# A change to a kernel

A Trainium2 kernel in raw Bass. Each change is traced through the code before it is run; then its result is given, and at the end why.

## The inputs

From the reference program:

~~~python
D_MODEL = 1024
BATCH = 1
SEQ = 256
DEPTH = 1
DEC_BATCH = 8
DEC_SEQ = 1
PAST_LEN = 2048
PAGE_SIZE = 128
HEAD_DIM = 64
D_RWKV = D_MODEL
N_HEADS = D_RWKV // HEAD_DIM
D_DECAY_LORA = 64
D_AAA_LORA = 64
D_GATE_LORA = 128
GN_EPS = 64e-5
D_CONV = D_MODEL
CONV_WIDTH = 31
LN_EPS = 1e-5
N_EXPERTS = 64
N_GROUPS = 8
TOPK_GROUPS = 4
TOP_K = 8
D_EXPERT = 256
D_SHARED = 256
ROUTED_SCALE = 2.5
MOE_BLOCK = 256
RMS_EPS = 1e-6
O_R = 0
O_K = O_R + D_RWKV
O_V = O_K + D_RWKV
O_W = O_V + D_RWKV
O_A = O_W + D_DECAY_LORA
O_G = O_A + D_AAA_LORA
C_RWKV = O_G + D_GATE_LORA
O_GLU = C_RWKV
O_MIX = O_GLU + 2 * D_CONV
C_IN = O_MIX + 2 * D_MODEL
kernel_name = 'rwkv7_conformer_conv_moe_hybrid_step'
~~~

The reference program's inputs, by name, type and shape:

~~~text
x_prompt: float32 [1, 256, 1024]
x_sample: float32 [8, 1, 1024]
state_wkv: float32 [1, 8, 16, 64, 64]
state_shift: float32 [1, 8, 1024]
state_conv: float32 [1, 8, 30, 1024]
norm1_g: float32 [1, 1024]
w_in: float32 [1, 1024, 7424]
mu_shift: float32 [1, 3328]
w0: float32 [1, 1024]
w_decay_up: float32 [1, 64, 1024]
a0: float32 [1, 1024]
a_up: float32 [1, 64, 1024]
g_up: float32 [1, 128, 1024]
k_k: float32 [1, 1024]
k_a: float32 [1, 1024]
r_k: float32 [1, 16, 64]
gn_g: float32 [1, 1024]
gn_b: float32 [1, 1024]
conv_w: float32 [1, 31, 1024]
conv_b: float32 [1, 1024]
cln_g: float32 [1, 1024]
cln_b: float32 [1, 1024]
w_out: float32 [1, 1024, 1024]
norm2_g: float32 [1, 1024]
w_router: float32 [1, 1024, 64]
e_bias: float32 [1, 64]
w_gate: float32 [1, 64, 1024, 256]
w_up: float32 [1, 64, 1024, 256]
w_down: float32 [1, 64, 256, 1024]
ws_gate: float32 [1, 1024, 256]
ws_up: float32 [1, 1024, 256]
ws_down: float32 [1, 256, 1024]
normf_g: float32 [1024]
~~~

## The kernel

This version passes the check below. Parts that the changes do not touch are left out, as marked.

~~~python
import numpy as np
from contextlib import ExitStack
import concourse.bass as bass
from concourse import mybir
F32 = mybir.dt.float32
U32 = mybir.dt.uint32
I32 = mybir.dt.int32
ALU = mybir.AluOpType
ACT = mybir.ActivationFunctionType
AX = mybir.AxisListType
D = 1024
NP = 256
NS = 8
NT = NP + NS
NCOL = NP + 2 * NS
KT = D // 128
NG = 4
CH = 64
# ... lines 19 to 21 left out
NE, FE = 64, 256
SLOTS = 64
MAXPASS = (NT + SLOTS - 1) // SLOTS
# ... lines 25 to 44 left out
def constants():
# ... lines 46 to 63 left out
    parts['slot'] = np.tile(np.arange(SLOTS * MAXPASS)[None, :], (128, 1))
# ... lines 65 to 78 left out
CONST_ARRAY, CONST_OFF = constants()
NCONST = CONST_ARRAY.shape[1]
def layer_step(nc, A, out, stop=9):
    ctx = ExitStack()
    with ctx:
        def sb(name, shape, dt=F32):
            return ctx.enter_context(nc.sbuf_tensor(name, shape, dt))
        def sem(name):
            return ctx.enter_context(nc.semaphore(name))
# ... lines 88 to 90 left out
            def take(self, *dims):
                n = int(np.prod(dims))
                ap = self.base[:, self.at:self.at + n]
                self.at += n
                assert self.at <= self.end, (self.at, self.end)
                names = 'abcd'[:len(dims)]
                if len(dims) > 1:
                    ap = ap.rearrange(f"p ({' '.join(names)}) -> p {' '.join(names)}",
                                      **{names[i]: dims[i] for i in range(len(dims))})
                return ap
# ... lines 101 to 104 left out
        K = {k: const[:, a:b] for k, (a, b) in CONST_OFF.items()}
        ident = K['ident']
        xrow0 = keep.at
        xrow = keep.take(3, D)
# ... lines 109 to 115 left out
        F = Arena(big, front0, TOTAL)
        C = F.take(KT, NCOL)
        GB = F.take(KT, NCOL)
# ... lines 119 to 133 left out
        GA = F.take(2, NCOL)
# ... lines 135 to 156 left out
        SM = F.take(16, CH)
        SMT = F.take(16, CH)
# ... lines 159 to 170 left out
        junk, shiftrows, convrows = flat(SMT), flat(AR), flat(X1)
# ... lines 172 to 178 left out
        qd = [nc.dram_tensor(f"qd{g}", (48, 256), F32).ap() for g in range(NG)]
        od = [nc.dram_tensor(f"od{g}", (128, 16), F32).ap() for g in range(NG)]
        ps = [ctx.enter_context(nc.psum_tensor(f"bank{i}", [128, 512], F32)) for i in range(8)]
        ZP, B = ps[0:2], ps[2:8]
        names = """
          small_in consts_in x_in vec_in lora_in wout_in hx_in sst_in qv_in os_in dve_chain act_chain xn_ready
          xt_mm xt_ready vec_mm vec_ready xstd_ready zt_mm z_free_dve z_free_act zs_ready lora_ready lora_mm
          lora_free sq_ready ss_mm root_ready dec_ready plain_ready dg_ready a_mm lmask_ready
# ... lines 187 to 193 stand in the diff
        scr_in = sem("scr_in")
        globals_ = locals()
        block = ctx.enter_context(nc.Block())
        def counted(eng):
            cnt = {}
            def note(ins, name):
                cnt[name] = cnt.get(name, 0) + 1
                ins.then_inc(S[name], 1)
            def link(ins, name):
                note(ins, name)
                eng.wait_ge(S[name], cnt[name])
            return note, link
        def settle(eng):
            eng.sem_inc(S['passed'], 1)
        def wait(eng, name, k):
            if k > 0:
                eng.wait_ge(S[name], k)
# ... lines 211 to 225 left out
        PASS = NE * SLOTS
        xg = nc.dram_tensor("xg", (NT, D), F32).ap()
        yrows = nc.dram_tensor("yrows", (MAXPASS * PASS, D), F32).ap()
        NSLOT = 4
        NXE, NYE, NIX = 3, 2, 8
        ring0 = TOTAL - NSLOT * 3 * 2048
        assert P2.at <= ring0, (P2.at, ring0)
        E = Arena(big, front0, ring0)
        x2p = E.take(3, D)
# ... lines 235 to 243 stand in the diff
        m8b = E.take(3, 8)
        den = E.take(3)
        gate = E.take(3, NE)
        posm = E.take(3, NE)
        cntf, cnti = E.take(1), E.take(1).bitcast(I32)
# ... lines 249 to 256 stand in the diff
        idxu = E.take(8).bitcast(U32)
        rowsu = E.take(8).bitcast(U32)
        noslot = E.take(8)
        xe = [E.take(D) for _ in range(NXE)]
        ye = [E.take(D) for _ in range(NYE)]
        slot_w = []
        for i in range(NSLOT):
            W_ = Arena(big, ring0 + i * 6144, ring0 + (i + 1) * 6144)
            slot_w.append((W_.take(2, KT, FE), W_.take(2, D)))
        back = big[:, ring0:ring0 + 24 * D].rearrange("p (t j d) -> p t j d", t=3, j=8)
        ps_idx, ps_x, ps_gu, ps_ht, ps_y = ps[0], (ps[1], ps[2]), (ps[3], ps[4]), ps[5], (ps[6], ps[7])
        xe1, ye1, oh1 = xe[0], ye[0], OH[0][:, :, 0:SLOTS]
        xeT1 = xeT[0].rearrange("p k n -> p (k n)")[:, 0:KT * SLOTS].rearrange("p (k n) -> p k n", k=KT)
        hid1 = hid[0][:, 0:2 * SLOTS]
        hT1 = hT[0].rearrange("p j n -> p (j n)")[:, 0:2 * SLOTS].rearrange("p (j n) -> p j n", j=2)
        for n in """wgu_in wd_in""".split():
            for i in range(NSLOT):
                S[f'{n}{i}'] = sem(f'{n}{i}')
        for i in range(NXE):
# ... lines 276 to 286 stand in the diff
            S[n] = sem(n)
        def load_item(sp, part, slot, src):
            if part < 2:
                dst, ap = slot_w[slot][0][:, part], src.rearrange("(p k) f -> p k f", k=KT)
            else:
                dst, ap = slot_w[slot][1], src.rearrange("(j p) d -> p j d", p=128)
            sp.dma_start(dst, ap).then_inc(S[('wgu_in', 'wgu_in', 'wd_in')[part] + str(slot)], 16)
        def expert_w(part, e):
            name = ('w_gate', 'w_up', 'w_down')[part]
            if isinstance(e, int):
# ... lines 297 to 305 stand in the diff
            for part, n in enumerate(('ws_gate', 'ws_up', 'ws_down')):
                load_item(sp, part, NSLOT - 1, A[n][0])
            for e in range(3):
                for part in range(3):
                    load_item(sp, part, e, expert_w(part, e))
            sp.wait_ge(S['h2_ready'], 6)
            sp.dma_start(wr, A['w_router'][0].rearrange("(p k) e -> p k e", k=KT)).then_inc(S['wr_in'], 16)
            sp.dma_start(ebias, A['e_bias'][0:1, :].partition_broadcast(128)).then_inc(S['wr_in'], 16)
            sp.wait_ge(S['x2_ready'], 3)
            sp.dma_start(grow, A['normf_g'].rearrange("(a d) -> a d", a=1).partition_broadcast(128)) \
              .then_inc(S['grow_in'], 16)
            sp.dma_start(xg[0:NP, :].rearrange("(t p) d -> p t d", p=128), x2p[:, 0:2, :]).then_inc(S['x2_out'], 16)
            sp.dma_start(xg[NP:NT, :], x2p[0:NS, 2, :]).then_inc(S['x2_out'], 16)
# ... lines 319 to 331 left out
            sp.wait_ge(S['cnt_ready'], 1)
            count = sp.value_load(cnti[0:1, 0:1])
            for c in range(1, MAXPASS):
                with sp.If(count > SLOTS * c):
                    if c == 1:
                        sp.wait_ge(S['yx_mm'], NPAIR)
                    with sp.Fori(0, NE) as e:
                        n = (c - 1) * NE + e
                        if c == 1:
                            with sp.If(e > 0):
                                sp.wait_ge(S['ov_pe'], 4 * n)
                                settle(sp)
                        else:
                            sp.wait_ge(S['ov_pe'], 4 * n)
                        for part, name in enumerate(('w_gate', 'w_up', 'w_down')):
                            ap = expert_w(part, e)
                            ap = (ap.rearrange("(p k) f -> p k f", k=KT) if part < 2
# ... lines 349 to 359 stand in the diff
            for t in range(3):
                r = tile_rows(t)
                pe.wait_ge(S['x2_ready'], t + 1)
                for k in range(KT):
                    ins = nc.tensor.transpose(B[2 * t + k // 4][:, 128 * (k % 4):128 * (k % 4) + r],
                                              x2p[0:r, t, 128 * k:128 * k + 128], ident[0:r, 0:r])
                    if k % 4 == 3:
                        note(ins, 'x2t_mm')
            pe.wait_ge(S['x2t_ready'], 6)
            pe.wait_ge(S['wr_in'], 32)
            for t in range(3):
                r = tile_rows(t)
                for k in range(KT):
                    ins = mm(B[5][0:r, 64 * t:64 * t + 64], x2T[:, k, 128 * t:128 * t + r], wr[:, k, :],
                             k == 0, k == KT - 1)
            note(ins, 'rt_mm')
# ... lines 376 to 394 left out
            for n, (t, h) in enumerate((t, h) for t in range(3) for h in range(2)):
                r = tile_rows(t)
                bank = ps[(4, 5, 6, 1, 2, 3)[n]]
                for j in range(2):
                    ins = mm(bank[0:r, :], hsh[:, j, 128 * t:128 * t + r], sw[1][:, j, 512 * h:512 * h + 512],
# ... lines 400 to 403 left out
            def lists(n, col, oh):
                for t in range(3):
                    r = tile_rows(t)
                    ins = mm(ps_idx[0:n, col:col + 1], oh[0:r, t, :], K['token'][0:r, t:t + 1], t == 0, t == 2)
                return ins
            def index(q):
                pe.wait_ge(S['oh_ready'], q + 1)
                wait(pe, 'idx_ready', 2 * q)
# ... lines 412 to 417 stand in the diff
                        ins = nc.tensor.transpose(ps_x[h][:, 128 * (k % 4):128 * (k % 4) + 128],
                                                  xe[q % NXE][:, 128 * k:128 * k + 128], ident)
                    note(ins, 'xtr_mm')
            def gate_up(q, k0, k1):
                if k0 == 0:
                    pe.wait_ge(S['xet_ready'], 2 * q + 2)
                    wait(pe, 'hid_ready', q - 1)
                    for e in (2 * q, 2 * q + 1):
                        pe.wait_ge(S[f'wgu_in{e % NSLOT}'], 32 * filled(e))
                bank = ps_gu[q % 2]
                for k in range(k0, k1):
                    for x in range(2):
                        lo = SLOTS * x
                        ins = mm(bank[lo:lo + SLOTS, :].rearrange("p (a f) -> p a f", a=2),
                                 xeT[q % 2][:, k, lo:lo + SLOTS], slot_w[(2 * q + x) % NSLOT][0][:, :, k, :],
                                 k == 0, k == KT - 1)
                if k1 == KT:
                    note(ins, 'h_mm')
            def turn_hidden(q):
                pe.wait_ge(S['hid_ready'], q + 1)
                wait(pe, 'ht_ready', q)
                for j in range(2):
                    ins = nc.tensor.transpose(ps_ht[:, 128 * j:128 * j + 128], hid[q % 2][:, 128 * j:128 * j + 128],
                                              ident)
                note(ins, 'htr_mm')
            def down(q):
                pe.wait_ge(S['ht_ready'], q + 1)
                wait(pe, 'ye_act', q)
                wait(pe, 'ye_dve', q)
                for e in (2 * q, 2 * q + 1):
                    pe.wait_ge(S[f'wd_in{e % NSLOT}'], 16 * filled(e))
                for h in range(2):
                    for j in range(2):
                        for x in range(2):
                            lo = SLOTS * x
                            ins = mm(ps_y[h][lo:lo + SLOTS, :], hT[q % 2][:, j, lo:lo + SLOTS],
                                     slot_w[(2 * q + x) % NSLOT][1][:, j, 512 * h:512 * h + 512], j == 0, j == 1)
                note(ins, 'yx_mm')
# ... lines 456 to 476 stand in the diff
                        pe.wait_ge(S['ye_act'], NPAIR)
                        pe.wait_ge(S['ye_dve'], NPAIR)
                    with pe.Fori(0, NE) as e:
                        n = (c - 1) * NE + e + 1
                        pe.wait_ge(S['ov_dve'], 5 * n - 4)
                        lists(SLOTS, 0, oh1).then_inc(S['ov_pe'], 1)
                        pe.wait_ge(S['ov_gath'], 16 * n)
                        settle(pe)
                        for k in range(KT):
                            ins = nc.tensor.transpose(ps_x[0][:, SLOTS * k:SLOTS * k + SLOTS],
                                                      xe1[0:SLOTS, 128 * k:128 * k + 128], ident[0:SLOTS, 0:SLOTS])
                        ins.then_inc(S['ov_pe'], 1)
                        pe.wait_ge(S['ov_act'], 3 * n - 2)
                        pe.wait_ge(S['ov_w'], 48 * n)
                        for part in range(2):
                            for j in range(2):
                                cc = SLOTS * (2 * part + j)
                                for k in range(KT):
                                    ins = mm(ps_gu[0][:, cc:cc + SLOTS],
                                             slot_w[0][0][:, part, k, 128 * j:128 * j + 128],
                                             xeT1[:, k, :], k == 0, k == KT - 1)
                        ins.then_inc(S['ov_pe'], 1)
                        pe.wait_ge(S['ov_dve'], 5 * n - 1)
                        for h in range(2):
                            for j in range(2):
# ... lines 502 to 507 stand in the diff
                act.wait_ge(S['h2_ready'], 2 * t + 2)
                link(fn(ye[1][0:r, :], xrow[0:r, t, :], ACT.Square, accum_out=stat[0:r, 9 + t:10 + t]), 'act_chain')
                note(fn(stat[0:r, 12 + t:13 + t], stat[0:r, 9 + t:10 + t], ACT.Sqrt, scale=1.0 / D,
                        bias=K['rms_eps'][0:r, :]), 'h2std_ready')
            for t in range(3):
                r = tile_rows(t)
                for h in range(2):
                    act.wait_ge(S['x2t_mm'], 2 * t + h + 1)
                    note(fn(x2T[:, 4 * h:4 * h + 4, 128 * t:128 * t + r],
                            B[2 * t + h][:, :].rearrange("p (k c) -> p k c", k=4)[:, :, 0:r], ACT.Copy), 'x2t_ready')
            act.wait_ge(S['rt_mm'], 1)
            act.wait_ge(S['sc_ready'], 1)
            for t in range(3):
                r = tile_rows(t)
                note(fn(sc[0:r, t, :], B[5][0:r, 64 * t:64 * t + 64], ACT.Sigmoid), 'sc_ready2')
            for j in range(2):
                act.wait_ge(S['shg_mm'], 2 * j + 1)
                note(fn(sgs[:, j, :], ps[j][:, 0:NT], ACT.Sigmoid), 'shs_ready')
            def turned(q):
                for h in range(2):
                    act.wait_ge(S['xtr_mm'], 2 * q + h + 1)
                    if h == 0:
                        wait(act, 'h_mm', q - 1)
                    note(fn(xeT[q % 2][:, 4 * h:4 * h + 4, :].rearrange("p k n -> p (k n)"), ps_x[h][:, :], ACT.Copy),
                         'xet_ready')
            def sigma(q):
                act.wait_ge(S['h_mm'], q + 1)
                wait(act, 'htr_mm', q - 1)
                note(fn(hid[q % 2], ps_gu[q % 2][:, 0:FE], ACT.Sigmoid), 'sig_ready')
            def hidden_turned(q):
                act.wait_ge(S['htr_mm'], q + 1)
                wait(act, 'yx_mm', q - 1)
# ... lines 540 to 560 stand in the diff
                        for b in range(NYE):
                            act.wait_ge(S[f'y_out{b}'], y_stores(b))
                    with act.Fori(0, NE) as e:
                        n = (c - 1) * NE + e + 1
                        act.wait_ge(S['ov_pe'], 4 * n - 2)
                        fn(xeT1.rearrange("p k n -> p (k n)"), ps_x[0][:, 0:KT * SLOTS], ACT.Copy) \
                            .then_inc(S['ov_act'], 1)
                        act.wait_ge(S['ov_pe'], 4 * n - 1)
                        fn(hid1, ps_gu[0][:, 0:2 * SLOTS], ACT.Sigmoid).then_inc(S['ov_act'], 1)
                        act.wait_ge(S['ov_pe'], 4 * n)
                        fn(ye1[0:SLOTS, 0:512], ps_y[0][0:SLOTS, :], ACT.Copy).then_inc(S['ov_act'], 1)
                        act.wait_ge(S['ov_act'], 3 * n)
                        act.wait_ge(S['ov_dve'], 5 * n)
                        act.dma_start(yrows[bass.ds(e * SLOTS + PASS * c, SLOTS), :], ye1[0:SLOTS, :]) \
                            .then_inc(S['ov_out'], 16)
                        act.wait_ge(S['ov_out'], 16 * n)
            for n, t in enumerate(TAIL):
                r = tile_rows(t)
                act.wait_ge(S['sum_ready'], n + 1)
# ... lines 580 to 582 left out
        def moe_dve(dve, note, link, v):
            M, AD = ALU.mult, ALU.add
            chain = 'dve_chain'
            dve.wait_ge(S['wo_mm'], 1)
# ... lines 587 to 594 left out
            dve.wait_ge(S['grow_in'], 16)
            dve.wait_ge(S['h2_ready'], 6)
            for t in range(3):
                r = tile_rows(t)
                dve.wait_ge(S['h2std_ready'], t + 1)
# ... lines 600 to 604 left out
            dve.wait_ge(S['wr_in'], 32)
            dve.wait_ge(S['sc_ready2'], 3)
# ... lines 607 to 643 left out
            link(v.tensor_copy(cnti, cntf), 'cnt_ready')
            def onehot(q):
                wait(dve, 'idx_mm', q - 1)
# ... lines 647 to 650 left out
            def fetch_rows(q):
                c = slice(q % NIX, q % NIX + 1)
                dve.wait_ge(S['idx_mm'], q + 1)
                if q >= NIX:
                    dve.wait_ge(S[f'gath{(q - NIX) % NXE}'], 16 * ((q - NIX) // NXE + 1))
                    dve.wait_ge(S[f'y_out{q % NYE}'], 16 * ((q - NIX) // NYE + 1))
                note(v.tensor_scalar(idxu[:, c], ps_idx[:, c], float(NOROW), None, AD), 'idx_ready')
                link(v.tensor_scalar(noslot[:, c], ps_idx[:, c], 0.0, float(NOROW), ALU.is_equal, M), chain)
                note(v.tensor_scalar(rowsu[:, c], noslot[:, c], K['slot_row'], float(2 * SLOTS * q), AD, AD),
                     'idx_ready')
            onehot(0)
            onehot(1)
            for j in range(2):
                dve.wait_ge(S['shs_ready'], j + 1)
                link(v.tensor_tensor(sgs[:, j, :], sgs[:, j, :], ps[j][:, 0:NT], M), chain)
                dve.wait_ge(S['shg_mm'], 2 * j + 2)
                note(v.tensor_tensor(hsh[:, j, :], sgs[:, j, :], ps[2 + j][:, 0:NT], M), 'shh_ready')
            for n, (t, h) in enumerate((t, h) for t in range(3) for h in range(2)):
                r = tile_rows(t)
                dve.wait_ge(S['shd_mm'], n + 1)
                x = xrow[0:r, t, 512 * h:512 * h + 512]
# ... lines 672 to 691 stand in the diff
            fetch_rows(2)
            pair(0)
            for t in range(3):
                link(v.tensor_scalar(code[:, t, :], K['slot'][:, 0:NE], float(SLOTS), 1.0, M, AD), chain)
            link(v.tensor_tensor(code, code, posm, AD), chain)
            for c in range(1, MAXPASS):
                link(v.tensor_scalar(sc, posm, float(SLOTS * c), float(PASS - SLOTS), ALU.is_ge, M), chain)
                link(v.tensor_tensor(code, code, sc, AD), chain)
            link(v.tensor_tensor(code, code, MK, M), chain)
            for t in range(3):
                link(v.max(out=code8[:, t, :], in_=code[:, t, :]), chain)
                link(v.tensor_tensor(E8, code[:, t, :].unsqueeze(1).broadcast_to([128, 8, NE]),
                                     code8[:, t, :].unsqueeze(2).broadcast_to([128, 8, NE]), ALU.is_equal), chain)
# ... lines 705 to 715 stand in the diff
                        for b in range(NXE):
                            dve.wait_ge(S[f'gath{b}'], 16 * len(range(b, NPAIR, NXE)))
                        for b in range(NYE):
                            dve.wait_ge(S[f'y_out{b}'], y_stores(b))
                    with dve.Fori(0, NE) as e:
                        n = (c - 1) * NE + e + 1
                        v.tensor_tensor(oh1, K['slot'][:, SLOTS * c:SLOTS * c + SLOTS].unsqueeze(1)
                                        .broadcast_to([128, 3, SLOTS]),
                                        posm[:, :, bass.ds(e, 1)].broadcast_to([128, 3, SLOTS]),
                                        ALU.is_equal).then_inc(S['ov_dve'], 1)
                        dve.wait_ge(S['ov_pe'], 4 * n - 3)
                        v.tensor_scalar(idxu[0:SLOTS, 0:1], ps_idx[0:SLOTS, 0:1], float(NOROW), None, AD) \
                            .then_inc(S['ov_dve'], 1)
                        dve.wait_ge(S['ov_act'], 3 * n - 1)
                        v.tensor_tensor(hid1, hid1, ps_gu[0][:, 0:2 * SLOTS], M).then_inc(S['ov_dve'], 1)
                        dve.wait_ge(S['ov_dve'], 5 * n - 2)
                        v.tensor_tensor(hT1.rearrange("p j n -> p (j n)"), hid1, ps_gu[0][:, 2 * SLOTS:4 * SLOTS], M) \
                            .then_inc(S['ov_dve'], 1)
# ... lines 734 to 758 stand in the diff
                                        in_offset=bass.IndirectOffsetOnAxis(ap=idxu[0:n, col:col + 1], axis=0),
                                        bounds_check=NT - 1, oob_is_err=False) \
                    .then_inc(S[sem_name], 16)
            pool.wait_ge(S['h2_ready'], 6)
            for x in xe:
# ... lines 764 to 776 stand in the diff
                    pool.wait_ge(S['ye_act'], q + 1)
                    pool.wait_ge(S['ye_dve'], q + 1)
                    pool.indirect_dma_start(out=yrows[0:PASS, :],
                                            out_offset=bass.IndirectOffsetOnAxis(ap=rowsu[:, c:c + 1], axis=0),
                                            in_=ye[q % NYE], in_offset=None, bounds_check=PASS - 1, oob_is_err=False) \
                        .then_inc(S[f'y_out{q % NYE}'], 16)
# ... lines 783 to 790 stand in the diff
                        with pool.Fori(0, NE) as e:
                            n = (c - 1) * NE + e + 1
# ... lines 793 to 813 stand in the diff
            sp.dma_start(xrow[:, 0:2, :], A['x_prompt'][0].rearrange("(t p) d -> p t d", p=128)) \
              .then_inc(S['x_in'], 16)
            sp.dma_start(xrow[0:NS, 2, :], A['x_sample'][:, 0, :]).then_inc(S['small_in'], 16)
            sp.dma_start(shiftrows[0:NS, :], A['state_shift'][0]).then_inc(S['small_in'], 16)
            sp.dma_start(grow, A['norm1_g'][0:1, :].partition_broadcast(128)).then_inc(S['small_in'], 16)
            n = 0
            for v in VECS:
# ... lines 821 to 834 left out
            def sample_vectors(g):
                sp.wait_ge(S['tr_free'], 8 * g + 2)
                sp.dma_start(qd[g], QR[0:48, :]).then_inc(S['qv_sent'], 16)
                sp.wait_ge(S['qv_sent'], 16 * (g + 1))
# ... lines 839 to 843 left out
            def after_sample_step(g):
                sp.wait_ge(S['os_ready'], g + 1)
                sp.dma_start(od[g], OS).then_inc(S['od_out'], 16)
                sp.wait_ge(S['od_out'], 16 * (g + 1))
                sp.dma_start(OR[0:NS, :], od[g].rearrange("(s p) n -> s (p n)", s=NS)).then_inc(S['os_in'], 16)
            def after_group(g):
                for s in range(NS):
                    sp.dma_start(state_rows(out['wkv_s'], s, g),
                                 SM[16 * s:16 * s + 16].rearrange("p a b -> p (a b)")).then_inc(S['samp_out'], 16)
# ... lines 853 to 856 left out
                if g + 1 < NG:
                    sp.wait_ge(S['samp_out'], 16 * NS * (g + 1))
# ... lines 859 to 888 left out
            sp.wait_ge(S['samp_out'], 16 * NS * NG)
# ... lines 890 to 895 left out
            sp.dma_start(hrow_x[0:NS, 2, :], A['x_sample'][:, 0, :]).then_inc(S['hx_in'], 16)
            moe_sp(sp)
        @block.tensor
        def _(pe):
            note, link = counted(pe)
            def mm(out_, lhsT, rhs, start=True, stop=True):
                return nc.tensor.matmul(out_, lhsT=lhsT, rhs=rhs, start=start, stop=stop)
# ... lines 903 to 939 left out
            def rkv_of_next(g, step):
                if g + 1 < NG:
                    at, end = 3 * step, 3 * step + 3
                    while at < end:
                        k0 = at % KT
                        k1 = min(KT, k0 + end - at)
# ... lines 946 to 955 left out
            for g in range(NG):
                z0 = 2 + NZ * g
                def ring_bank():
                    i = ring[0]
                    ring[0] += 1
                    wait(pe, 'tr_free', i - 2)
                    return B[(1, 4, 5)[i % 3]]
                wait(pe, 'gd_ready', g)
                wait(pe, 'gstd_ready', 2 * g)
# ... lines 965 to 976 left out
                wait(pe, 'ma_ready', g)
# ... lines 978 to 1128 left out
            for k in range(KT):
                pe.wait_ge(S['merged_ready'], k + 1)
# ... lines 1131 to 1139 left out
        def _(act):
# ... lines 1141 to 1187 left out
            for g in range(NG):
# ... lines 1189 to 1208 left out
                def gate_tile(i):
                    act.wait_ge(S['zt_mm'], z0 + i + 1)
                    dst = GA[:, i - 10, :] if i < 12 else GB[:, 2 * g + i - 12, :]
# ... lines 1212 to 1215 left out
                def copy_samples():
                    b = from_ring()
                    wait(act, 'qv_sent', 16 * g)
# ... lines 1219 to 1225 left out
                def copy_new_conv():
                    b = from_ring()
                    wait(act, 'conv_out', 32 * g)
# ... lines 1229 to 1254 left out
                wait(act, 'state_out', 32 * g)
# ... lines 1256 to 1277 left out
        def _(dve):
# ... lines 1279 to 1310 left out
            for g in range(NG):
# ... lines 1312 to 1322 left out
                for p in range(2):
# ... lines 1324 to 1326 left out
                    if p == 0:
                        wait(dve, 'tr_free', 8 * g)
                        wait(dve, 'tapm', (2 * CW - 1) * g)
# ... lines 1330 to 1339 left out
                dve.wait_ge(S['prep_act'], 2 * g + 2)
# ... lines 1341 to 1358 left out
                def taps():
                    for w in range(CW):
# ... lines 1361 to 1364 left out
                        else:
                            dve.wait_ge(S['tap'], CW * g + w)
                            note(v.scalar_tensor_tensor(out=acc, in0=u, scalar=cw, in1=acc, op0=M, op1=AD), 'tap')
                        yield
                tap = taps()
# ... lines 1370 to 1392 left out
                for i, m in enumerate(LEVELS):
                    some_taps(1)
                    dve.wait_ge(S['y_mm'], 5 * g + i + 1)
                    wait(dve, 'tt_mm', 5 * g + i)
# ... lines 1397 to 1403 left out
                qk = lambda q: QV[:, q, :].unsqueeze(1).broadcast_to([128, 16, CH])
                row = lambda x: x.unsqueeze(2).broadcast_to([128, 16, CH])
                def sample_part(c):
                    if c == 0:
                        dve.wait_ge(S['qv_in'], 16 * 5 * (g + 1))
                        dve.wait_ge(S['sst_in'], 16 * 8 * (g + 1))
                        link(v.tensor_tensor(SMT, SM, qk(4), M), chain)
                        link(v.tensor_reduce(SA, SMT, AX.X, AD), chain)
                        link(v.tensor_tensor(SM, SM, qk(1), M), chain)
                    elif c == 1:
                        link(v.tensor_tensor(SMT, row(SA), qk(5), M), chain)
# ... lines 1415 to 1421 stand in the diff
                wait(dve, 's_mm', NCH * g)
                wait(dve, 'o_mm', NCH * g)
                wait(dve, 'tr_free', 8 * g)
                note(v.memset(S_st[0], 0.0), 'state_zero')
                dve.wait_ge(S['state_zero'], g + 1)
                for c in range(NCH):
                    n = NCH * g + c
# ... lines 1429 to 1468 left out
                dve.wait_ge(S['tap'], CW * (g + 1))
# ... lines 1470 to 1496 left out
                link(v.tensor_tensor(MA[:, k, :], MA[:, k, :], CD[:, k, :], AD), 'merged_ready')
            moe_dve(dve, note, link, v)
        @block.gpsimd
        def _(pool):
            note, link = counted(pool)
            gp = nc.gpsimd
            pool.wait_ge(S['xn_ready'], 3)
            pool.dma_start(out['shift_p'][0], xrow[127:128, 1, :]).then_inc(S['shift_out'], 16)
            pool.dma_start(out['shift_s'][0], xrow[0:NS, 2, :]).then_inc(S['shift_out'], 16)
# ... lines 1506 to 1529 left out
            for g in range(NG):
# ... lines 1531 to 1536 left out
                for i in range(NPAIR // NG):
                    r = 2 * SLOTS * (NPAIR // NG * g + i)
                    pool.dma_start(yrows[r:r + 2 * SLOTS, :], const[:, 0:D]).then_inc(S['yrows_in'], 16)
# ... lines 1540 to 1559 left out
~~~

## The check

Each version is built for the chip and then run in the instruction-level simulator with its race detector on. The run must end, and the outputs must be finite and agree with the reference within bounds. A version can fail by a data race, a semaphore race, a deadlock, NaN or inf, wrong values, a read of memory that it has not written, or a refusal by the build. The simulator fills memory that was never written with NaN and refuses most reads of bytes that still belong to an earlier tile. The race detector takes semaphore waits and drains, with what follows from them, as order. Queue order serves between TensorE's matmuls and transposes, except in the row-tile case below; on another engine it does not order a compute instruction's write after an earlier compute instruction's read, whatever the distance. It also counts as data races, when nothing orders them, two engines on one PSUM bank and 32-partition quadrant, reads included; two matmuls from different row tiles of one tiling mode into one bank and quadrant; and two Pool instructions in which different Q7 cores both read or both write the same 16 partitions, the cores being counted from each operand's start partition. A wait on an engine's compute instruction covers its earlier compute instructions. Most reads of SBUF or PSUM bytes last written under another tensor's name are refused, padding included.

## Change 1, to the kernel above

~~~diff
--- before.py
+++ after.py
@@ -187,7 +187,7 @@
           tr_mm tr_free y_mm y_ready t_mm tt_mm t_ready tt_ready zq_mm zq_ready u_mm ust_ready o_mm o_ready s_mm
           s_ready state_zero state_out qs_ready os_ready conv_out samp_out tapm gm_mm gd_ready gsq_ready gv_mm gstd_ready
           bo_in bo_mm ma_ready shift_out zero_ready c_ready cm_mm cd_ready csq_ready cv_mm cstd_ready cs_sig cn_ready
-          merged_ready wo_mm prep_act qv_sent tap sm_ready xe_zero od_out
+          merged_ready wo_mm prep_act qv_sent tap xe_zero od_out
         """.split()
         S = {n: sem(n) for n in names}
         win_in = [sem(f"win_in{i}") for i in range(NW)]
@@ -235,9 +235,13 @@
         x2T = E.take(KT, NT)
         hsh = E.take(2, NT)
         sgs = E.take(2, NT)
+        GT = [x[:, j, :] for x in (hsh, sgs) for j in range(2)]
         wr = E.take(KT, NE)
         ebias = E.take(NE)
-        sc, bi, bm, rp, MK = (E.take(3, NE) for _ in range(5))
+        sc, rp, MK = (E.take(3, NE) for _ in range(3))
+        bibm = E.take(6 * NE)
+        bi, bm = (bibm[:, 3 * NE * i:3 * NE * i + 3 * NE].rearrange("p (t e) -> p t e", t=3) for i in range(2))
+        OHg = bibm.rearrange("p (t x n) -> p t x n", t=3, x=2)
         m8 = E.take(24, 8)
         gs, gm, gpen = (E.take(3, 8) for _ in range(3))
         G1, G2 = E.take(3, 8, 8), E.take(3, 8, 8)
@@ -249,8 +253,12 @@
         OH = [E.take(3, 2 * SLOTS) for _ in range(2)]
         code, code8, gate8 = E.take(3, NE), E.take(3, 8), E.take(3, 8)
         rowf, rowu = E.take(3, 8), E.take(3, 8).bitcast(U32)
+        gate8e, gate8l, rowl = E.take(3, 8), E.take(3, 8), E.take(3, 8).bitcast(U32)
         E8 = E.take(8, NE)
         NPAIR = NE // 2
+        NLATE = 4
+        FIRST = NPAIR - NLATE
+        early = [x2p[:, i, :] for i in range(3)]
         xeT = [E.take(KT, 2 * SLOTS) for _ in range(2)]
         hid = [E.take(FE) for _ in range(2)]
         hT = [E.take(2, 2 * SLOTS) for _ in range(2)]
@@ -276,11 +284,11 @@
             S[f'gath{i}'] = sem(f'gath{i}')
         for i in range(NYE):
             S[f'y_out{i}'] = sem(f'y_out{i}')
-        for i in range(5):
-            S[f'back_in{i}'] = sem(f'back_in{i}')
+        for i in range(3):
+            S[f'early_in{i}'] = sem(f'early_in{i}')
         for n in """
-          idx_mm idx_ready xtr_mm x2_out ov_gath passed ov_out code_ready sum_ready ov_pe ov_act ov_dve
-          sc_ready2 hsg_ready grow_in wr_in h2_ready h2std_ready x2_ready x2t_mm x2t_ready rt_mm sc_ready
+          idx_mm idx_ready xtr_mm x2_out ov_gath passed ov_out code_ready sum_ready og_ready g_mm g_ready cb_mm cb_sum early_sum back_in ov_pe ov_act ov_dve
+          sc_ready2 grow_in wr_in h2_ready h2std_ready x2_ready x2t_mm x2t_ready rt_mm sc_ready
           mk_ready pos_mm cnt_ready shg_mm shs_ready shh_ready shd_mm shy_ready oh_ready xet_ready h_mm
           yrows_in sig_ready hid_ready htr_mm ht_ready yx_mm ye_act ye_dve ov_w fin_std fin_ready fin_out rout_ready
         """.split():
@@ -297,9 +305,14 @@
                 return A[name][0, e]
             return A[name][0, bass.ds(e, 1)].rearrange("a r c -> (a r) c")
         def y_stores(b):
-            return 16 * len(range(b, NPAIR, NYE))
+            return 16 * len(range(b, FIRST, NYE))
+        TAIL = (0, 2, 1)
         def filled(e):
             return e // NSLOT + 1 + (e % NSLOT == NSLOT - 1)
+        COMB = tuple((t, h) for t in TAIL for h in range(2))
+        ROW_LIMIT = 2 * SLOTS * FIRST
+        def comb_bank(q, n):
+            return ps[(1, 2, 0, 3, 5, 6)[n]] if q == NPAIR - 1 else ps[(1, 2, 0)[n % 3]]
         def moe_sp(sp):
             sp.wait_ge(S['xn_ready'], 3)
             sp.dma_start(grow, A['norm2_g'][0:1, :].partition_broadcast(128)).then_inc(S['grow_in'], 16)
@@ -349,11 +362,11 @@
                                   else ap.rearrange("(j p) d -> p j d", p=128))
                             dst = slot_w[0][0][:, part] if part < 2 else slot_w[0][1]
                             sp.dma_start(dst, ap).then_inc(S['ov_w'], 16)
-            sp.wait_ge(S['fin_ready'], 3)
-            sp.dma_start(out['y_p'][0].rearrange("(t p) d -> p t d", p=128), xrow[:, 0:2, :]).then_inc(S['fin_out'], 16)
-            sp.dma_start(out['y_s'][:, 0, :], xrow[0:NS, 2, :]).then_inc(S['fin_out'], 16)
-            sp.wait_ge(S['fin_out'], 32)
-        TAIL = (0, 2, 1)
+            for n, t in enumerate(TAIL):
+                sp.wait_ge(S['fin_ready'], n + 1)
+                dst = out['y_p'][0, 128 * t:128 * t + 128, :] if t < 2 else out['y_s'][:, 0, :]
+                sp.dma_start(dst, xrow[0:tile_rows(t), t, :]).then_inc(S['fin_out'], 16)
+            sp.wait_ge(S['fin_out'], 48)
         def tile_rows(t):
             return 128 if t < 2 else NS
         def moe_pe(pe, note, mm):
@@ -412,6 +425,8 @@
                 note(lists(2 * SLOTS, q % NIX, OH[q % 2]), 'idx_mm')
             def turn(q):
                 pe.wait_ge(S[f'gath{q % NXE}'], 16 * (q // NXE + 1))
+                if q == NPAIR - 1:
+                    pe.wait_ge(S['cb_sum'], 6)
                 for h in range(2):
                     wait(pe, 'xet_ready', 2 * q - 1 + h)
                     for k in range(4 * h, 4 * h + 4):
@@ -456,21 +471,49 @@
             for q in range(3):
                 index(q)
             turn(0)
+            def turn_gates(q):
+                pe.wait_ge(S['og_ready'], q - FIRST + 1)
+                pe.wait_ge(S['idx_ready'], 2 * NPAIR)
+                wait(pe, 'g_ready', q - FIRST)
+                for t in range(3):
+                    r = tile_rows(t)
+                    ins = nc.tensor.transpose(ps_idx[:, 128 * t:128 * t + r],
+                                              OHg[0:r, t, :, :].rearrange("p x n -> p (x n)"), ident[0:r, 0:r])
+                note(ins, 'g_mm')
+            def combine(q):
+                pe.wait_ge(S['g_ready'], NLATE)
+                pe.wait_ge(S['ye_act'], q + 1)
+                pe.wait_ge(S['ye_dve'], q + 1)
+                pe.wait_ge(S['xet_ready'], 2 * min(q + 3, NPAIR))
+                for n, (t, h) in enumerate(COMB):
+                    r = tile_rows(t)
+                    i = 6 * (q - FIRST) + n
+                    wait(pe, 'cb_sum', 6 * (q - FIRST) if q == NPAIR - 1 else i - 2)
+                    note(mm(comb_bank(q, n)[0:r, :], GT[q - FIRST][:, 128 * t:128 * t + r],
+                            ye[q % NYE][:, 512 * h:512 * h + 512]), 'cb_mm')
             for q in range(NPAIR):
                 if q + 3 < NPAIR:
                     index(q + 3)
+                if q in (FIRST + 1, FIRST + 2):
+                    turn_gates(2 * q - FIRST - 2)
+                    turn_gates(2 * q - FIRST - 1)
+                if q >= FIRST + 2:
+                    combine(q - 2)
+                if q == 4:
+                    count = pe.value_load(cnti[0:1, 0:1])
                 gate_up(q, 0, 4)
                 if q:
                     turn_hidden(q - 1)
+                if q == NPAIR - 1:
+                    down(q - 1)
                 gate_up(q, 4, KT)
-                if q:
+                if 0 < q < NPAIR - 1:
                     down(q - 1)
                 if q + 1 < NPAIR:
                     turn(q + 1)
+            combine(NPAIR - 2)
             turn_hidden(NPAIR - 1)
             down(NPAIR - 1)
-            pe.wait_ge(S['cnt_ready'], 1)
-            count = pe.value_load(cnti[0:1, 0:1])
             for c in range(1, MAXPASS):
                 with pe.If(count > SLOTS * c):
                     if c == 1:
@@ -502,6 +545,7 @@
                                 ins = mm(ps_y[h][0:SLOTS, :], hT1[:, j, :],
                                          slot_w[0][1][:, j, 512 * h:512 * h + 512], j == 0, j == 1)
                         ins.then_inc(S['ov_pe'], 1)
+            combine(NPAIR - 1)
         def moe_act(act, note, link, fn):
             for t in range(3):
                 r = tile_rows(t)
@@ -540,21 +584,27 @@
                 note(fn(hT[q % 2].rearrange("p j n -> p (j n)"), ps_ht[:, 0:FE], ACT.Copy), 'ht_ready')
             def store(q):
                 act.wait_ge(S['yx_mm'], q + 1)
-                wait(act, f'y_out{q % NYE}', 16 * (q // NYE))
+                if q < FIRST + NYE:
+                    wait(act, f'y_out{q % NYE}', 16 * (q // NYE))
+                else:
+                    act.wait_ge(S['cb_mm'], 6 * (q - NYE - FIRST + 1))
                 note(fn(ye[q % NYE][:, 0:512], ps_y[0][:, :], ACT.Copy), 'ye_act')
             turned(0)
             for q in range(NPAIR):
                 if q:
                     hidden_turned(q - 1)
+                if q == NPAIR - 1:
+                    store(q - 1)
                 sigma(q)
-                if q:
+                if q == 4:
+                    act.wait_ge(S['cnt_ready'], 1)
+                    count = act.value_load(cnti[0:1, 0:1])
+                if 0 < q < NPAIR - 1:
                     store(q - 1)
                 if q + 1 < NPAIR:
                     turned(q + 1)
             hidden_turned(NPAIR - 1)
             store(NPAIR - 1)
-            act.wait_ge(S['cnt_ready'], 1)
-            count = act.value_load(cnti[0:1, 0:1])
             for c in range(1, MAXPASS):
                 with act.If(count > SLOTS * c):
                     if c == 1:
@@ -672,20 +722,65 @@
                 note(v.tensor_tensor(x, x, ps[(4, 5, 6, 1, 2, 3)[n]][0:r, :], AD), 'shy_ready')
             def hidden(q):
                 dve.wait_ge(S['sig_ready'], q + 1)
-                link(v.tensor_tensor(hid[q % 2], hid[q % 2], ps_gu[q % 2][:, 0:FE], M), 'hsg_ready')
+                link(v.tensor_tensor(hid[q % 2], hid[q % 2], ps_gu[q % 2][:, 0:FE], M), chain)
                 note(v.tensor_tensor(hid[q % 2], hid[q % 2], ps_gu[q % 2][:, FE:2 * FE], M), 'hid_ready')
             def take(q):
                 dve.wait_ge(S['yx_mm'], q + 1)
-                wait(dve, f'y_out{q % NYE}', 16 * (q // NYE))
+                if q < FIRST + NYE:
+                    wait(dve, f'y_out{q % NYE}', 16 * (q // NYE))
+                else:
+                    dve.wait_ge(S['cb_mm'], 6 * (q - NYE - FIRST + 1))
                 note(v.tensor_copy(ye[q % NYE][:, 512:1024], ps_y[1][:, :]), 'ye_dve')
             def pair(q):
                 if q + 3 < NPAIR:
                     fetch_rows(q + 3)
                 if q + 4 < NPAIR:
                     onehot(q + 4)
+                if q in (FIRST + 1, FIRST + 2):
+                    late_gates(2 * q - FIRST - 2)
+                    late_gates(2 * q - FIRST - 1)
+                if q >= FIRST + 2:
+                    add_late(q - 2)
+                if q == NPAIR - 1:
+                    add_early(16, 24)
+                    take(q - 1)
                 hidden(q)
-                if q:
+                if 0 < q < NPAIR - 1:
                     take(q - 1)
+                if q in (FIRST + 1, FIRST + 2):
+                    add_early(8 * (q - FIRST - 1), 8 * (q - FIRST))
+            def late_gates(q):
+                wait(dve, 'g_mm', q - FIRST)
+                link(v.tensor_tensor(OHg, K['slot'][:, 0:SLOTS].unsqueeze(1).unsqueeze(1)
+                                     .broadcast_to([128, 3, 2, SLOTS]),
+                                     posm[:, :, 2 * q:2 * q + 2].unsqueeze(3).broadcast_to([128, 3, 2, SLOTS]),
+                                     ALU.is_equal), chain)
+                note(v.tensor_tensor(OHg, OHg, gate[:, :, 2 * q:2 * q + 2].unsqueeze(3)
+                                     .broadcast_to([128, 3, 2, SLOTS]), M), 'og_ready')
+                dve.wait_ge(S['g_mm'], q - FIRST + 1)
+                note(v.tensor_copy(GT[q - FIRST], ps_idx[:, 0:NT]), 'g_ready')
+            def add_late(q):
+                dve.wait_ge(S['early_sum'], 8 * min(q - FIRST + 1, 3))
+                for n, (t, h) in enumerate(COMB):
+                    r = tile_rows(t)
+                    i = 6 * (q - FIRST) + n
+                    dve.wait_ge(S['cb_mm'], i + 1)
+                    wait(dve, 'cb_sum', i - 5)
+                    x = xrow[0:r, t, 512 * h:512 * h + 512]
+                    note(v.tensor_tensor(x, x, comb_bank(q, n)[0:r, :], AD), 'cb_sum')
+                    if q == NPAIR - 1 and h == 1:
+                        dve.wait_ge(S['cb_sum'], i + 1)
+                        note(v.memset(den[:, 0:1], 0.0), 'sum_ready')
+            def add_early(k0, k1):
+                wait(dve, 'cb_sum', 6 * (k0 // 8))
+                for k in range(k0, k1):
+                    t, j = TAIL[k // 8], k % 8
+                    r = tile_rows(t)
+                    dve.wait_ge(S[f'early_in{k % 3}'], 16 * (k // 3 + 1))
+                    wait(dve, 'early_sum', k)
+                    note(v.scalar_tensor_tensor(out=xrow[0:r, t, :], in0=early[k % 3][0:r, :],
+                                                scalar=gate8e[0:r, t, j:j + 1], in1=xrow[0:r, t, :], op0=M, op1=AD),
+                         'early_sum')
             for q in range(2):
                 fetch_rows(q)
                 onehot(q + 2)
@@ -705,11 +800,19 @@
                 link(v.tensor_tensor(E8, E8, gate[:, t, :].unsqueeze(1).broadcast_to([128, 8, NE]), M), chain)
                 link(v.tensor_reduce(gate8[:, t, :], E8, AX.X, AD), chain)
             link(v.tensor_scalar(rowf, code8, -1.0, None, AD), chain)
+            link(v.scalar_tensor_tensor(out=gate8e, in0=rowf, scalar=float(ROW_LIMIT), in1=gate8, op0=ALU.is_lt, op1=M),
+                 chain)
+            link(v.scalar_tensor_tensor(out=gate8l, in0=rowf, scalar=float(PASS), in1=gate8, op0=ALU.is_ge, op1=M), chain)
+            link(v.tensor_scalar(code8, rowf, float(PASS), float(4 * MAXPASS * PASS), ALU.is_lt, M), chain)
+            link(v.tensor_tensor(code8, code8, rowf, AD), chain)
+            link(v.tensor_copy(rowl, code8), chain)
             link(v.tensor_copy(rowu, rowf), 'code_ready')
             for q in range(1, NPAIR):
                 pair(q)
+                if q == 4:
+                    count = dve.value_load(cnti[0:1, 0:1])
+            add_late(NPAIR - 2)
             take(NPAIR - 1)
-            count = dve.value_load(cnti[0:1, 0:1])
             for c in range(1, MAXPASS):
                 with dve.If(count > SLOTS * c):
                     if c == 1:
@@ -734,25 +837,22 @@
                         dve.wait_ge(S['ov_pe'], 4 * n)
                         v.tensor_copy(ye1[0:SLOTS, 512:1024], ps_y[1][0:SLOTS, :]).then_inc(S['ov_dve'], 1)
                         dve.wait_ge(S['ov_out'], 16 * n)
+            with dve.If(count > SLOTS):
+                dve.wait_ge(S['back_in'], 16 * 24)
+                for t in TAIL:
+                    r = tile_rows(t)
+                    for j in range(8):
+                        link(v.scalar_tensor_tensor(out=xrow[0:r, t, :], in0=back[0:r, t, j, :],
+                                                    scalar=gate8l[0:r, t, j:j + 1], in1=xrow[0:r, t, :], op0=M, op1=AD),
+                             chain)
+            add_late(NPAIR - 1)
             dve.wait_ge(S['grow_in'], 32)
-            q = 0
-            def finish(n, t):
+            for n, t in enumerate(TAIL):
                 r = tile_rows(t)
                 dve.wait_ge(S['fin_std'], n + 1)
                 link(v.reciprocal(stat[0:r, 6 + t:7 + t], stat[0:r, 3 + t:4 + t]), chain)
                 note(v.scalar_tensor_tensor(out=xrow[0:r, t, :], in0=xrow[0:r, t, :], scalar=stat[0:r, 6 + t:7 + t],
                                             in1=grow[0:r, :], op0=M, op1=M), 'fin_ready')
-            for n, t in enumerate(TAIL):
-                r = tile_rows(t)
-                for j in range(8):
-                    if j == 0 or (j == 4 and t < 2):
-                        dve.wait_ge(S[f'back_in{q}'], 64 if t < 2 else 128)
-                        q += 1
-                    link(v.scalar_tensor_tensor(out=xrow[0:r, t, :], in0=back[0:r, t, j, :], scalar=gate8[0:r, t, j:j + 1],
-                                                in1=xrow[0:r, t, :], op0=M, op1=AD), chain if j < 7 else 'sum_ready')
-                if n:
-                    finish(n - 1, TAIL[n - 1])
-            finish(2, TAIL[2])
         def moe_pool(pool, link, gp):
             def fetch(n, x, col, sem_name):
                 pool.indirect_dma_start(out=x[0:n, :], out_offset=None, in_=xg,
@@ -764,13 +864,18 @@
                 link(gp.memset(x, 0.0), 'xe_zero')
             pool.wait_ge(S['x2_out'], 32)
             pool.wait_ge(S['yrows_in'], 16 * NPAIR)
-            for i in range(NPAIR + 4):
+            pool.wait_ge(S['x2t_mm'], 6)
+            link(gp.memset(x2p[:, 2, :], 0.0), 'xe_zero')
+            for i in range(NPAIR + 1):
                 if i < NPAIR:
                     q = i
                     pool.wait_ge(S['idx_ready'], 2 * q + 1)
                     wait(pool, 'xtr_mm', 2 * (q - NXE + 1))
                     fetch(2 * SLOTS, xe[q % NXE], q % NIX, f'gath{q % NXE}')
-                if i >= 4:
+                if i == 4:
+                    pool.wait_ge(S['cnt_ready'], 1)
+                    count = pool.value_load(cnti[0:1, 0:1])
+                if i >= 4 and i - 4 < FIRST:
                     q = i - 4
                     c = q % NIX
                     pool.wait_ge(S['idx_ready'], 2 * q + 2)
@@ -783,8 +888,14 @@
             pool.wait_ge(S['code_ready'], 1)
             for b in range(NYE):
                 pool.wait_ge(S[f'y_out{b}'], y_stores(b))
-            pool.wait_ge(S['cnt_ready'], 1)
-            count = pool.value_load(cnti[0:1, 0:1])
+            for k in range(24):
+                t, j = TAIL[k // 8], k % 8
+                r = tile_rows(t)
+                wait(pool, 'early_sum', k - 2)
+                pool.indirect_dma_start(out=early[k % 3][0:r, :], out_offset=None, in_=yrows[0:PASS, :],
+                                        in_offset=bass.IndirectOffsetOnAxis(ap=rowu[0:r, t, j:j + 1], axis=0),
+                                        bounds_check=ROW_LIMIT - 1, oob_is_err=False) \
+                    .then_inc(S[f'early_in{k % 3}'], 16)
             with pool.If(count > SLOTS):
                 for c in range(1, MAXPASS):
                     with pool.If(count > SLOTS * c):
@@ -793,21 +904,18 @@
                             pool.wait_ge(S['ov_dve'], 5 * n - 3)
                             settle(pool)
                             fetch(SLOTS, xe1, 0, 'ov_gath')
-            for c in range(MAXPASS):
+            for c in range(1, MAXPASS):
                 with pool.If(count > SLOTS * c):
                     with pool.If(count < SLOTS * (c + 1) + 1):
-                        if c:
-                            pool.wait_ge(S['ov_out'], 16 * NE * c)
-                        q = -1
+                        pool.wait_ge(S['ov_out'], 16 * NE * c)
                         for t in TAIL:
                             r = tile_rows(t)
                             for j in range(8):
-                                if j == 0 or (j == 4 and t < 2):
-                                    q += 1
                                 pool.indirect_dma_start(
                                     out=back[0:r, t, j, :], out_offset=None, in_=yrows[0:PASS * (c + 1), :],
-                                    in_offset=bass.IndirectOffsetOnAxis(ap=rowu[0:r, t, j:j + 1], axis=0)) \
-                                    .then_inc(S[f'back_in{q}'], 16)
+                                    in_offset=bass.IndirectOffsetOnAxis(ap=rowl[0:r, t, j:j + 1], axis=0),
+                                    bounds_check=PASS * (c + 1) - 1, oob_is_err=False) \
+                                    .then_inc(S['back_in'], 16)
         @block.sync
         def _(sp):
             sp.dma_start(const, A['const']).then_inc(S['consts_in'], 16)
@@ -1415,7 +1523,7 @@
                         link(v.tensor_tensor(SM, SM, SMT, SU), chain)
                     elif c == 2:
                         link(v.tensor_tensor(SMT, row(QVV), qk(2), M), chain)
-                        link(v.tensor_tensor(SM, SM, SMT, AD), 'sm_ready')
+                        link(v.tensor_tensor(SM, SM, SMT, AD), chain)
                     else:
                         link(v.tensor_tensor(SMT, SM, qk(0), M), chain)
                         link(v.tensor_reduce(OS, SMT, AX.X, AD), 'os_ready')
~~~

### Trace

1. Hunks in order.
 - Semaphores: `sm_ready`, `hsg_ready` and five `back_in{i}` go. `early_in0..2`, `og_ready`, `g_mm`, `g_ready`, `cb_mm`, `cb_sum`, `early_sum` and one `back_in` arrive.
 - Buffers: `GT` over `hsh`/`sgs`, `OHg` over `bi`/`bm`, `early` over `x2p`, and three new 24-float tiles.
 - Constants: `NLATE`=4, `FIRST`=28, `ROW_LIMIT`=3584, `COMB`, `comb_bank`.
 - SP: three output DMAs, `fin_out` 48.
 - PE: `turn` gains a wait; `turn_gates`, `combine`, an earlier `value_load`, `down(30)` moved.
 - ACT: `store` waits on `cb_mm` for q>=30; `store(30)` and `value_load` moved.
 - DVE: `late_gates`, `add_late`, `add_early`, `gate8e`/`gate8l`/`rowl`, a `dve.If` around the overflow sums, a shorter tail.
 - Pool: a memset of `x2p[:, 2, :]`, 28 stores, 24 early gathers, and `back` gathers only for c>=1.
 - Sample part: `sm_ready` becomes `chain`.

2. Aliases. Does `GT` overwrite a live `hsh`? DVE waited `shd_mm` for all six shared products, long before pair 29, so the PE reads of `hsh` are over. `OHg` has 3·2·64 = 384 elements, equal to `6 * NE`. `early` overwrites `x2p` after Pool's `x2_out` 32 and `x2t_mm` 6, which end the SP and PE reads. Slot 2 held only 8 written rows, and the linked memset fills all 128 with zeros, so a skipped gather row is finite and is multiplied by a zero in `gate8e`.

3. `pe.value_load` at q==4 has no `cnt_ready` wait. Is `cnti` written by then? `index(7)` has waited `oh_ready` 8, and DVE issues `onehot` after the linked `cnti` copy. A wait on an engine's compute instruction covers its earlier compute instructions, so this closes. ACT and Pool wait for `cnt_ready` explicitly.

4. Gates, q=28..31. In trip 29 PE runs `turn_gates(28)` and `(29)`, waiting `og_ready` 1 and 2 and `idx_ready` 64. `fetch_rows(31)` in `pair(28)` supplies the last of these. Columns 0..263 of `ps_idx` fit one bank. `late_gates(29)` waits `g_mm` 1 before rewriting `OHg`, and `turn_gates(29)` waits `g_ready` 1 before rewriting bank 0. Trip 30 repeats this for 30 and 31.

5. Banks in `combine`. `combine(28)` at trip 30 uses banks 1,2,0,1,2,0. It waits `xet_ready` 62, so ACT has finished reading `ps_x` for pair 30, and `g_ready` 4 frees bank 0. Matmul i=3 waits `cb_sum` 1 before reusing bank 1. `turn(31)` waits `cb_sum` 6. `combine(29)` waits `xet_ready` 64 and starts with `cb_sum` 4. `combine(31)` adds banks 3, 5 and 6: `ye_act` 32 covers ACT's read of bank 6, and the preceding `down(31)` waited `ht_ready` 32, covering banks 3 and 5. The Trainium skill's PSUM page makes a shared bank and quadrant an error even for reads, and these waits separate the engines when no overflow pass runs.

6. Does the reordered end lock up? Trip 31: PE does `combine(29)`, half of `gate_up(31)`, `turn_hidden(30)`, `down(30)`. ACT does `hidden_turned(30)`, `store(30)` (`yx_mm` 31, `cb_mm` 6), then `sigma(31)`. DVE does `add_late(29)` (`early_sum` 16), `add_early(16, 24)`, `take(30)`, `hidden(31)`. Each wait names something already issued. Then `combine(30)` meets `add_late(30)`, and `down(31)` meets `take(31)`. No cycle here.

7. Early gathers. Pool waits `y_out0` and `y_out1` at 224 each, which is 14 stores each, 28 in all. Gather k=3 waits `early_sum` 1, so slot 0 has been read. DVE's k=23 waits `early_in2` 128, which is 8 gathers. `xrow` updates alternate under `cb_sum` and `early_sum`: `add_early(8, 16)` waits 6 and `add_late(30)` waits 24. These close.

8. The new `with dve.If(count > SLOTS):` contains `link(v.scalar_tensor_tensor(... back ...), chain)`, run over 3 tiles × 8 entries = 24 times at build. `link` calls `note`, which does `cnt[name] = cnt.get(name, 0) + 1` in Python and `ins.then_inc(S[name], 1)`, then emits `eng.wait_ge(S[name], cnt[name])`. The Python count rises by 24 whether or not the chip enters the block. Does anything after the block use the same name? The tail does: `link(v.reciprocal(stat[0:r, 6 + t:7 + t], ...), chain)`, with `chain = 'dve_chain'`.

9. With C increments before the block, the first reciprocal is traced as number C+25 and is followed by a wait for `dve_chain` >= C+25. If `count` <= 64 the block is skipped. The semaphore then reaches C+1 after that reciprocal and nothing else raises it: DVE is standing on the wait, and the name is DVE's own chain. `add_late(31)` between them uses absolute `cb_sum` numbers and adds nothing. `fin_ready` stays at 0, SP waits for `fin_ready` 1, and the run cannot end. The other overflow bodies use computed absolute thresholds such as `5 * n - 2`, not `link`.

10. Is the block skipped? 264 tokens × 8 choices over 64 experts is 33 per expert on average, and a maximum above 64 is nearly twice that. The draw and the routing lines are not printed, so this is likely, not certain. If the block is entered, the count agrees, but another question opens: after the last overflow trip PE goes on to `combine(31)` and writes bank 6. Its only waits are `cb_sum` 18, `ye_act` 32, `ye_dve` 32 and the like, all met before the overflow. ACT's last `fn(ye1[0:SLOTS, 0:512], ps_y[0][0:SLOTS, :], ACT.Copy)` reads bank 6 with no wait on PE's side, so a bank conflict is possible on that path.

11. Remaining places. `rowl` adds 81920 to rows below 4096, so `bounds_check` skips them. The final `fin_out` 48 matches three DMAs. ACT's final Square lines are left out, so their scratch output cannot be checked against `ye[1]`.

12. Ranking: with no expert above 64 tokens, DVE stalls for ever at the first `reciprocal` link, on every schedule, 24 short. With an overflow, the bank 6 race is the risk. The forecast is a hang at the tail.

Verdict before the run: it deadlocks (chance of passing: 4 in 100).

### Result

The version deadlocked.

~~~text
DeadlockException: Deadlock detected!
simulate(): machine quiescent with 10 timeline(s) still parked — deadlock:
  Core 0: DVE waits for an instruction of its own.
  The program has branches, so an instruction said to be still to come may never run.
  Core 0: DVE is stuck at I-9121 (TensorScalarPtr, kernel.py:854): dve_chain (Sem110) is 330 and must be >= 354. DVE I-9123 (Reciprocal, kernel.py:853) would add 1, but comes 1 instruction after this wait, on the same engine; 1 more instruction would add to it.
  Core 0: SP is stuck at I-647 (DMACopy, kernel.py:368): fin_ready (Sem250) is 0 and must be >= 1. DVE I-9121 (TensorScalarPtr, kernel.py:854) would add 1, but DVE is stuck at it; 2 more instructions would add to it.
  Core 0: PE is stuck at I-10521 (EventSemaphore, just after kernel.py:1010): barrier_Pool_Activation_PE_DVE_SP_release (Sem97) is 0 and must be >= 1. PL I-10528 (EventSemaphore) would add 4, but comes 1 instruction after I-10527, where PL is stuck.
  Core 0: ACT is stuck at I-10519 (EventSemaphore, just after kernel.py:1251): barrier_Pool_Activation_PE_DVE_SP_release (Sem97) is 0
~~~

## Trying a fix

Steps 8 and 9 found it: DVE holds `dve_chain` at 330 against 354, exactly the 24 `link` calls inside the skipped `dve.If(count > SLOTS)`, so `fin_ready` stays 0. The block needs a name whose Python count no later unconditional wait uses; `early_sum` serves without another semaphore.

~~~diff
--- before.py
+++ after.py
@@ -845,5 +845,5 @@
                         link(v.scalar_tensor_tensor(out=xrow[0:r, t, :], in0=back[0:r, t, j, :],
                                                     scalar=gate8l[0:r, t, j:j + 1], in1=xrow[0:r, t, :], op0=M, op1=AD),
-                             chain)
+                             'early_sum')
             add_late(NPAIR - 1)
             dve.wait_ge(S['grow_in'], 32)
~~~

When the block is skipped, the first `reciprocal` should wait for 330 and pass. When it is entered, its links count 25 to 48; the only later wait on `early_sum` is 24 in `add_late(31)`. Its sums stay chained. The 24 missing counts show the block was skipped, so the open bank 6 question is not exercised. The remaining risk is a race that the deadlock hid. Chance of passing: 83 in 100.

The patched version passed the check.

The run confirms the patch on the skipped path; it was not run on a chip. The patch cures the fault, adds no order and gives up nothing of the change: the 24 late sums stay chained when the block is entered. That path was not run. Another place to mend is there: where an overflow pass has run, PE should wait for ACT's last overflow copy out of bank 6 before `combine(NPAIR - 1)`, and that wait must not stand on the path that skips the pass.

## Why change 1 failed

The rule: a count kept in Python while the kernel is built equals the semaphore only if each counted instruction runs. It comes from the kernel's own `counted` code and the result. Before the change these lines were protected because the sums over `back` ran in every case and the overflow trips used computed thresholds. A chip would hang as well: a wait that nothing can meet is unsatisfiable there too.

The trace in hindsight. The forecast was right, and steps 8 and 9 decided it. The result settles step 10's doubt about the draw: the block was skipped. Step 10's second risk, PE writing bank 6 in `combine(NPAIR - 1)` after an overflow pass with no wait on ACT's last read, stands in the printed lines, and the patched version still has it. No run took that path. Step 11 left ACT's final Square open because its lines are left out; the passing run reported no race there.

To carry over. When a change puts instructions that bump a build-time semaphore count inside a run-time `If`, check whether any later wait outside the block uses the same counter, and trace the path on which the block is skipped.
